# A change to a kernel

A Trainium2 kernel in Tile. Each change is traced through the code before it is run; then its result is given, and at the end why.

## The inputs

From the reference program:

~~~python
D_MODEL = 1024
BATCH = 1
SEQ = 1024
DEPTH = 2
EPS = 1e-6
ROPE_THETA = 10000.0
MASK_VALUE = -1e30
DN_HEADS = 4
DN_DK = 128
DN_DV = 128
DN_CONV = 4
DN_CHUNK = 64
SC_CHANNELS = 512
SC_CONV = 3
HG_HEADS = 4
HG_DK = 128
HG_DV = 128
HG_CHUNK = 64
SWA_PATTERNS = ((128, 1), (512, 4), (2048, 16))
SWA_HEADS = 4
SWA_DH = 128
FFN_HIDDEN = -(-8 * D_MODEL // (3 * 256)) * 256
DN_W = DN_HEADS * DN_DK
DN_VW = DN_HEADS * DN_DV
AB_SPLITS = (2 * DN_W + DN_VW, DN_VW, DN_HEADS, DN_HEADS, SC_CHANNELS, SC_CHANNELS, SC_CHANNELS)
AB_IN = sum(AB_SPLITS)
AB_OUT = DN_VW + SC_CHANNELS
HG_W = HG_HEADS * HG_DK
HG_VW = HG_HEADS * HG_DV
SWA_W = len(SWA_PATTERNS) * SWA_HEADS * SWA_DH
CD_SPLITS = (HG_W, HG_W, HG_VW, HG_VW, SWA_W, SWA_W, SWA_W)
CD_IN = sum(CD_SPLITS)
CD_OUT = HG_VW + SWA_HEADS * SWA_DH
N_EVEN = (DEPTH + 1) // 2
N_ODD = DEPTH // 2
kernel_name = 'hybrid_deltanet_shortconv_hgrn2_dilated_swa'
_drawn_inputs = setup_inputs
def setup_inputs(seed: int = 0) -> dict:
    key = jax.random.key(seed)
    keys = iter(jax.random.split(key, 24))
    f32 = jnp.float32
    def dense(shape, fan_in):
        return jax.random.normal(next(keys), shape, f32) * (fan_in ** -0.5)
    def gain(shape):
        return 1.0 + 0.02 * jax.random.normal(next(keys), shape, f32)
    x = jax.random.normal(next(keys), (BATCH, SEQ, D_MODEL), f32)
    norm_mix_g = gain((DEPTH, D_MODEL))
    norm_ffn_g = gain((DEPTH, D_MODEL))
    norm_final_g = gain((D_MODEL,))
    ab_w_in = dense((N_EVEN, D_MODEL, AB_IN), D_MODEL)
    dn_conv_w = dense((N_EVEN, DN_CONV, 2 * DN_W + DN_VW), DN_CONV)
    dn_a_log = jnp.log(jax.random.uniform(next(keys), (N_EVEN, DN_HEADS), f32, 1.0, 16.0))
    dt = jnp.exp(jax.random.uniform(next(keys), (N_EVEN, DN_HEADS), f32, math.log(1e-3), math.log(1e-1)))
    dn_dt_bias = dt + jnp.log(-jnp.expm1(-dt))
    dn_norm_g = gain((N_EVEN, DN_DV))
    sc_conv_w = dense((N_EVEN, SC_CONV, SC_CHANNELS), SC_CONV)
    ab_w_out = dense((N_EVEN, AB_OUT, D_MODEL), AB_OUT)
    cd_w_in = dense((N_ODD, D_MODEL, CD_IN), D_MODEL)
    hg_lower_bounds = 0.1 * jax.random.normal(next(keys), (N_ODD, HG_W), f32)
    hg_norm_g = gain((N_ODD, HG_DV))
    cd_w_out = dense((N_ODD, CD_OUT, D_MODEL), CD_OUT)
    ffn_w_gate = dense((DEPTH, D_MODEL, FFN_HIDDEN), D_MODEL)
    ffn_w_up = dense((DEPTH, D_MODEL, FFN_HIDDEN), D_MODEL)
    ffn_w_down = dense((DEPTH, FFN_HIDDEN, D_MODEL), FFN_HIDDEN)
    return {'x': x, 'norm_mix_g': norm_mix_g, 'norm_ffn_g': norm_ffn_g, 'norm_final_g': norm_final_g,
            'ab_w_in': ab_w_in, 'dn_conv_w': dn_conv_w, 'dn_a_log': dn_a_log, 'dn_dt_bias': dn_dt_bias,
            'dn_norm_g': dn_norm_g, 'sc_conv_w': sc_conv_w, 'ab_w_out': ab_w_out,
            'cd_w_in': cd_w_in, 'hg_lower_bounds': hg_lower_bounds, 'hg_norm_g': hg_norm_g,
            'cd_w_out': cd_w_out, 'ffn_w_gate': ffn_w_gate, 'ffn_w_up': ffn_w_up, 'ffn_w_down': ffn_w_down}
def setup_inputs(seed=0):
    import zlib
    import numpy as np
    out = dict(_drawn_inputs(seed))
    spreads = {}
    factors = {'norm_ffn_g': 3.262, 'norm_final_g': 2.998, 'dn_norm_g': 7.178, 'hg_norm_g': 8.0}
    for name, (base, spread) in spreads.items():
        noise = np.random.default_rng([zlib.crc32(name.encode()), seed]).standard_normal(out[name].shape)
        drawn = base * np.exp(spread * noise) if base else spread * noise
        out[name] = jnp.asarray(drawn.astype(out[name].dtype))
    for name, factor in factors.items():
        out[name] = (out[name] * factor).astype(out[name].dtype)
    return out
~~~

## The kernel

This version passes the check below. Parts that the changes do not touch are left out, as marked.

~~~python
from contextlib import ExitStack
import numpy as np
import concourse.bass as bass
import concourse.tile as tile
from concourse import mybir
from concourse._compat import with_exitstack
F32 = mybir.dt.float32
F32R = mybir.dt.float32r
I32 = mybir.dt.int32
AF = mybir.ActivationFunctionType
ALU = mybir.AluOpType
PSUM = bass.MemoryType.PSUM
DRAM = bass.MemoryType.DRAM
MULT, ADD, SUB, MAX, MIN = ALU.mult, ALU.add, ALU.subtract, ALU.max, ALU.min
P = 128
T_LEN = 1024
DM = 1024
KT = DM // P
NH = 2
HT = 512
ALL = slice(0, HT)
EPS = 1e-6
NEG = -1e30
NF = 22
# ... lines 25 to 30 stand in the diff
LV_SMALL = (1, 2, 4, 8, 16)
CX = 3 * P + P + 96
# ... lines 33 to 35 left out
    for layer in range(2):
        n += [("g", layer, f) for f in range(NF)] + [("u", layer, f) for f in range(NF)]
    return {k: i for i, k in enumerate(n)}
W_AT = weight_chunks()
@with_exitstack
def hybrid_trunk_kernel(ctx: ExitStack, tc: tile.TileContext, x_t, w_all, w_down, w_ba, vecs, c_f, c_i, c_rope, out):
    nc = tc.nc
    V, S, G, T = nc.vector, nc.scalar, nc.gpsimd, nc.tensor
    dma = nc.sync.dma_start
    def pool(name, side="left", space=None):
# ... lines 46 to 52 left out
    ring = ctx.enter_context(pool("ring", side="right"))
    const = ctx.enter_context(pool("const", side="right"))
    ps = ctx.enter_context(pool("ps", space=PSUM))
    dr = ctx.enter_context(pool("dr", space=DRAM))
# ... lines 57 to 69 left out
    def psg():
        return ps.tile([P, HT], F32, tag="g", name="psg", bufs=2)
    def psu():
        return ps.tile([P, HT], F32, tag="u", name="psu", bufs=3)
    def psm():
        return ps.tile([P, HT], F32, tag="m", name="psm", bufs=3)
    def split(hi, lo, src, eng=V):
        S.copy(hi, src)
        eng.tensor_tensor(lo, src, hi.bitcast(F32), op=SUB)
    def unit():
        return ring.tile([P, 2, DM], F32R, tag="w", name="w", bufs=4)
    def wload(*names, ahead=0):
        us = []
        for n in names:
            us.append(unit())
            raw = ring.tile([P, DM], F32, tag="raw", name="raw", bufs=2)
# ... lines 86 to 89 left out
    def wk(w, i):
        return tuple(w[i][:, z, :].rearrange("p (k c) -> p k c", k=KT) for z in range(2))
    def mm3(o, terms, first=True, last=True, **kw):
# ... lines 93 to 99 left out
    def proj(w, hn, order=range(KT), o=None, first=True, last=True):
        o = psu() if o is None else o
        mm3(o, [(w[0][:, k, :], w[1][:, k, :], hk(hn, 0, k), hk(hn, 1, k)) for k in order], first, last)
        return o
    def quarter(pool_=None, name="hn"):
        p, n = (hnp, 8) if pool_ is None else (pool_, 6)
        return tuple(p.tile([P, KH, HT], F32R, tag="hn", name=name + "hl"[z], bufs=n) for z in range(2))
# ... lines 107 to 109 left out
        def __init__(self, es):
            self.hp = es.enter_context(pool("trunk", side="right"))
            self.short = es.enter_context(ExitStack())
            self.p = self.short.enter_context(pool("tmp", side="right"))
            self.h = {}
            self.acc, self.sq = {}, {}
        def tmp(self, tag, shape=(HT,), bufs=1, dt=F32):
            return self.p.tile([P] + list(shape), dt, tag=tag, name=tag, bufs=bufs)
        def begin(self, half, src, ds=range(KT)):
# ... lines 119 to 126 left out
        def piece(self, half, d, eng=None, cols=ALL, n=None, alone=True):
# ... lines 128 to 141 left out
        def sums(self, half, cols=ALL):
# ... lines 143 to 155 left out
        def inverse(self, st, rows, n):
            T.transpose(st[:, P:P + n * 32], rows, ident[0:n * 32, 0:n * 32])
            v = self.tmp("v4", (4,), 2)[:, 0:n]
            V.tensor_copy(v, st[:, P:P + n * 32:32])
            return self.power(v)
# ... lines 161 to 164 left out
        def rms(self, half, cols=ALL):
            return self.inverse(*self.sums(half, cols))
# ... lines 167 to 185 left out
        def scale(self, half, row, pb, ks=range(KT)):
            for k in ks:
                h = self.at(half, k)
                V.scalar_tensor_tensor(h, h, vec[:, row + k:row + k + 1], pb, op0=MULT, op1=MULT)
        def norm(self, half, row, dg=None):
# ... lines 191 to 196 left out
    def splits(q, src, ks=((0, 2), (2, 4)), eng=V):
# ... lines 198 to 200 left out
        pb = tr.spread(dg)
        b11, b21 = quarter(), quarter()
# ... lines 203 to 207 left out
    class Up:
        def __init__(self, layer, left):
            self.layer, self.left, self.n = layer, left, 0
            self.hid = dr.tile([NH, NF, P, HT], F32, name=f"hid{layer}")
            self.ts = dr.tile([4, NF // 2, P, HT], F32, name=f"ts{layer}")
            self.sums_d = dr.tile([4, P, ND], F32, name=f"sd{layer}")
            self.tiles, self.mid, self.blocks, self.block = {}, {}, 0, None
            self.units = {f: {} for f in range(NF)}
# ... lines 216 to 225 stand in the diff
            i = self.n - 9
            return self.right.tile([P, 2, DM], F32R, tag=f"w{i % 6}", name="w", bufs=1) if i >= 0 and i % 6 < 2 else unit()
        def part(self, f, src, left, right, later=None, u=None):
            u = u or self.take()
# ... lines 230 to 236 left out
        def named(self, f, u, left, right):
            v = u.rearrange("p z (k c) -> p z k c", k=KT)
            for i, n in enumerate((left, right)):
                if n:
                    self.units[f][n] = tuple(v[:, z, i * KH:(i + 1) * KH] for z in range(2))
        def sums(self, a, b):
            s = self.left.tile([P, DM], F32, tag="s", name="ws", bufs=1)
            G.tensor_tensor(s[:, HT:], b[:, :HT], b[:, HT:], op=ADD)
            G.tensor_tensor(s[:, :HT], s[:, HT:], a[:, :HT], op=SUB)
            return s
        def sums_late(self, a, b, s):
            G.tensor_tensor(b[:, :HT], a[:, :HT], b[:, :HT], op=SUB)
            G.tensor_tensor(a[:, HT:], a[:, HT:], s[:, :HT], op=SUB)
        def part_a(self, f, a):
            self.part(f, a, "a11", "a12")
        def part_b(self, f, s):
            self.part(f, s, "s2", "s1")
        def part_c(self, f, b):
            self.part(f, b, "s3", "a22")
        def part_d(self, f, a):
            self.part(f, a, None, "s4")
        def prod(self, o, f, name, b, first=True, last=True, ks=range(KH)):
            w = self.units[f][name]
            mm3(o, [(w[0][:, k, :], w[1][:, k, :], b[0][:, k, :], b[1][:, k, :]) for k in ks], first, last,
                skip_group_check=True)
        def p1(self, f, b):
            self.x[f] = psu()
            self.prod(self.x[f], f, "a11", b)
        def p2(self, f, b, y):
            self.y[f] = y
            self.prod(y, f, "a12", b)
        def snap(self, f):
            g = self.g1[f] = self.gate()
            S.copy(g, self.x[f])
            return g
        def add11(self, f, g):
            V.tensor_tensor(g, g, self.y.pop(f), op=ADD)
# ... lines 274 to 277 left out
        def scratch(self, name):
            return self.snaps.tile([P, HT], F32, tag="kl", name=name, bufs=6)
        def p5(self, f, t1, z):
            self.z[f] = z
            self.prod(z, f, "s1", t1)
        def kept(self, left, name):
            if left:
                return self.scratch(name)
            return self.right.tile([P, HT], F32, tag="kr", name=name, bufs=2)
        def p6(self, f, t2):
            self.prod(self.x[f], f, "s2", t2, first=False)
            s = self.u2[f] = self.kept(f < 3, "u2")
            S.copy(s, self.x[f])
        def p7(self, f, t3):
            self.prod(self.x[f], f, "s3", t3, first=False)
        def add22(self, f):
            c = self.c22[f] = self.kept(f >= 3, "c22")
            S.copy(c, self.x[f])
            V.tensor_tensor(c, c, self.z[f], op=ADD)
# ... lines 297 to 354 left out
        def prepared(self, f, src, left, right, u=None):
            todo = []
            self.part(f, src, left, right, todo.append, u)
            return todo[0]
# ... lines 359 to 414 left out
        def last_pair(self, b11, b21, b22, t1, t2, t3, t4, hx):
# ... lines 416 to 418 left out
                return self.left.tile([P, DM], F32, tag="spare", name="raw", bufs=1)
            def other():
                return self.left.tile([P, DM], F32, tag="s", name="raw", bufs=1)
            def turn():
                return ring.tile([P, DM], F32, tag="raw", name="raw", bufs=2)
# ... lines 424 to 429 left out
                q = (p or hnp).tile([P, KH, HT], F32R, tag="hn", name="hidq", bufs=6 if p else 8)
# ... lines 431 to 483 left out
            self.end(f, t4, b22)
        def turn(self, tr, row, b11, b21, hx, close, left, right):
            def sub(eng, dst, x, y):
                eng.tensor_tensor(dst, x, y, op=SUB)
# ... lines 488 to 499 stand in the diff
            self.named(1, xu, "s2", "s1")
            self.part_a(0, g0)
            self.part_a(1, ga)
            self.part_a(2, w2)
# ... lines 504 to 506 left out
            low = self.prepared(0, s, "s2", "s1")
# ... lines 508 to 532 left out
            def high(t, src, cs=(lo, hi)):
                for c in cs:
                    S.copy(t[0][:, c, :], src[:, c, :])
            def rest(t, src):
                for c in (lo, hi):
                    sub(V, t[1][:, c, :], src[:, c, :], t[0][:, c, :].bitcast(F32))
# ... lines 539 to 596 left out
            low = self.prepared(3, a, "a11", "a12")
            self.end(0, t4, b22)
            low()
            s = self.sums(a, b)
            self.w3 = a, b, s
# ... lines 602 to 607 stand in the diff
        places = iter("hhxxxx" "hhhhxx" "hhxxxx" "hhhhxx" "hhxxxx" "xxhhhh")
        x = [up.bank, psm(), psm(), psm()]
        z = [psg(), psg(), psu(), psu()]
        def weights(src, n):
            w = unit()
            raw = ring.tile([P, DM], F32, tag="raw", name="raw", bufs=2)
# ... lines 614 to 619 left out
            q = p.tile([P, KH, HT], F32R, tag="hn", name="hidq", bufs=b)
# ... lines 621 to 624 left out
        def add(half, d, o, cols=ALL, done=True):
# ... lines 626 to 652 left out
        b1, b2 = slice(0, NK), slice(NK, NF)
# ... lines 654 to 662 left out
        for n, (w_src, _, banks, new, then) in enumerate(products):
# ... lines 664 to 710 left out
    def mixer_ab(hn, rb, hp, tr, first, later, second, close, wba):
# ... lines 712 to 722 left out
        tri, turn = masks[:, 0, :], masks[:, 1, :]
# ... lines 724 to 726 left out
        def lead(o, half, carry=None):
# ... lines 728 to 734 left out
        sums = psm()
# ... lines 736 to 752 left out
        def terms(i, ks, wz, hz, first=False, last=False):
# ... lines 754 to 758 left out
        terms(0, (0,), 0, 0, first=True)
# ... lines 760 to 762 left out
        terms(1, ka, 0, 0, first=True)
# ... lines 764 to 771 left out
        parts = tr.sums(0)
        os3.append(proj(wk(wvz, 0), hn[0], (0,), last=False))
        r = tr.inverse(*parts)
        u, raw = later
        S.copy(u[:, 0, :], raw)
        wvz.append(u)
        proj(wk(wvz, 0), hn[0], (1, 2, 3), os3[2], first=False, last=False)
        pb = tr.spread(r)
        proj(wk(wvz, 0), hn[0], range(KH, KT), os3[2], first=False)
# ... lines 781 to 795 left out
        proj(wk(wqk, 1), hn[1], range(1, KT), early[1, 1], first=False)
# ... lines 797 to 799 left out
        with ExitStack() as es:
# ... lines 801 to 880 left out
                        cs = fil.tile([P, 2 + T_LEN], F32, tag="cs", name="cs", bufs=1)
# ... lines 882 to 908 left out
            if True:
# ... lines 910 to 984 left out
                def step(u, i):
# ... lines 986 to 988 left out
                    elif k == "A" and waiting:
                        chunk_mats(*waiting.pop(0))
                for u in range(8):
# ... lines 992 to 1006 left out
                    waiting.append((h, half, kk, v))
# ... lines 1008 to 1229 left out
            work, left = small(), [0]
            def tick():
                left[0] -= 1
                if left[0] < 1:
                    left[0] = next(work, 1000)
            with tc.manual_schedule(engines={mybir.EngineType.PE}):
                left[0] = next(work)
# ... lines 1237 to 1243 stand in the diff
        scr_g = dr.tile([NH, 4, P, HT], F32, name="scr_g")
        SCALE = P ** -0.5
        with ExitStack() as es:
            def tl(tag, shape=(HT,), bufs=1):
                return wp.tile([P] + list(shape), F32, tag=tag, name=tag, bufs=bufs)
            def hl(tag, shape=(HT,), bufs=1):
                return hp.tile([P] + list(shape), F32, tag=tag, name=tag, bufs=bufs)
            def c4(ap):
                return ap.rearrange("p (c t) -> p c t", c=4)
            def v_rows(w, tick, dst, tts=range(8)):
                v = [u.rearrange("p z (k e) -> p z k e", k=KH) for u in w]
                for tt in tts:
                    half, j = divmod(tt, 4)
                    o = psu()
                    t = slice(j * P, (j + 1) * P)
                    mm3(o[:, 0:256], [(hk(hn[half], 0, k)[:, t], hk(hn[half], 1, k)[:, t], v[k // KH][:, 0, k % KH],
# ... lines 1260 to 1265 stand in the diff
            raw = vec[:, R_LB:R_LB + 4]
            V.tensor_tensor(e, raw, raw, op=SUB)
            S.activation(e, e, AF.Exp)
            V.reciprocal(s2, e)
# ... lines 1270 to 1275 left out
            G.memset(attn, 0.0)
            st, carry = hl("st", (3, P)), hl("carry", (P,))
            vts, raws = {}, {}
            def hgrn_v(pair, w, tick, tts=range(8)):
# ... lines 1280 to 1285 stand in the diff
            def hgrn_w(h):
# ... lines 1287 to 1304 stand in the diff
                t = hl("t", bufs=1)
                S.activation(t, b, AF.Exp, scale=-1.0)
# ... lines 1307 to 1335 left out
                def take(lev, od):
                    V.copy_predicated(ac, ci[:, lev, None, :].to_broadcast([P, 4, 32]), c4(od))
# ... lines 1338 to 1427 left out
                o = psg()
                for c in range(4):
                    T.transpose(o[:, c * P:(c + 1) * P], os_[:, c, :], ident)
                go = hl("e4", (4, P), 3)
# ... lines 1432 to 1454 stand in the diff
                def part(o, tt, ks):
                    t = slice(tt % 4 * P, tt % 4 * P + P)
                    mm3(o, [(hk(hn[tt // 4], 0, k)[:, t], hk(hn[tt // 4], 1, k)[:, t], v[k // 2][:, 0, k % 2],
                             v[k // 2][:, 1, k % 2]) for k in ks], ks[0] == 0, ks[-1] == KT - 1)
# ... lines 1459 to 1462 left out
                for tts in ((0, 1, 2), (3,), (4,), (5, 6, 7)):
                    os_ = [psu() for _ in tts]
                    for ks in ((range(0, 2), range(2, 4), range(4, 6), range(6, 8)) if len(tts) > 1 else (range(KT),)):
                        for tt, o in zip(tts, os_):
                            part(o, tt, ks)
# ... lines 1468 to 1491 stand in the diff
                sv = scr_v[p][:, h * P:(h + 1) * P]
                if p == 0:
                    dma(vp, sv.rearrange("(j i) d -> i j d", i=P))
                elif p == 1:
                    s4 = sv.rearrange("(b i r) d -> i b r d", b=2, r=4)
# ... lines 1497 to 1506 left out
            class Attend:
                def __init__(self, h, p, q, k, vp):
                    self.h, self.p, self.q, self.k, self.vp = h, p, q, k, vp
                    self.tiles = [1 + ((p == 0 and j > 0) or (p == 1 and j % 2 == 1)) for j in range(8)]
                    self.sc, self.pt, self.po = {}, {}, None
                    self.st = tl("stat", (8, 2), 3)
                def blocks(self, n):
                    a = 0
                    for j in (2 * n, 2 * n + 1):
                        m = self.tiles[j]
                        yield j, j % 4, m, slice(a, a + m * P)
                        a += m * P
                def scores(self, n):
                    if self.p == 2:
# ... lines 1521 to 1528 stand in the diff
                        nm = self.st[:, j, 0:1]
                        V.tensor_tensor_reduce(s[:, z], o[:, z], mk, -SCALE, 3e38, ADD, MIN, nm)
# ... lines 1531 to 1541 stand in the diff
                        z = slice(j * 64, (j + 1) * 64)
                        nm = self.st[:, j, 0:1]
                        V.tensor_tensor_reduce(s[:, z], o[:, z], swam2, -SCALE, 3e38, ADD, MIN, nm)
                        S.activation(s[:, z], s[:, z], AF.Exp, scale=-1.0, bias=nm, accum_out=self.st[:, j, 1:2])
# ... lines 1546 to 1606 left out
            def combine(h, g, ol, sums):
# ... lines 1608 to 1634 left out
                yield
                o = psu()
                for j in range(4):
                    T.transpose(o[:, j * P:(j + 1) * P], t[0][:, j, 0:P], ident)
# ... lines 1639 to 1645 stand in the diff
                    h, half = divmod(u, 2)
                    while have_c[0] <= h or have_v[0] <= h // 2:
# ... lines 1648 to 1664 stand in the diff
                        line[1][0].flip(line[1][1])
                    if line[0]:
                        line[0][0].outputs(line[0][1])
                    late[:] = [c for c in late if next(c, late) is None]
                    line = [line[1], nxt]
                    busy[0] = any(line) or bool(late)
# ... lines 1671 to 1717 stand in the diff
    mes = ExitStack()
    hp = mes.enter_context(pool("mix"))
    dma(vec, vecs)
    tr.begin(0, x_t[0], (0,))
    hn = [[quarter(), quarter()] for _ in range(NH)]
# ... lines 1723 to 1725 left out
        hi, lo = hk(hn[half], 0, d), hk(hn[half], 1, d)
        S.activation(hi, x, AF.Copy, scale=g)
        V.scalar_tensor_tensor(lo, x, g, hi.bitcast(F32), op0=MULT, op1=SUB)
    def second(step, r=[]):
# ... lines 1730 to 1741 left out
        u, raw = unit(), ring.tile([P, DM], F32, tag="raw", name="raw", bufs=2)
# ... lines 1743 to 1750 left out
    E = mybir.EngineType
    ordered = ExitStack()
    ordered.enter_context(tc.manual_schedule(engines={E.PE, E.DVE, E.Activation}))
    V.memset(rb[1], 0.0)
    warm = psg()
    for _ in range(4):
# ... lines 1757 to 1766 left out
    u, raw = w0
# ... lines 1768 to 1771 left out
    first = [[u], []]
    first[0].append(arrived(*w1))
    w0, w1 = coming(("ab", 8)), coming(("ab", 12))
    ring.tile([P, 24], F32, name="pad")
# ... lines 1776 to 1787 left out
        pb = tr.spread(dg)
# ... lines 1789 to 1792 left out
    def gain(half, d, cols=ALL):
        h = tr.at(half, d)[:, cols]
        S.activation(h, h, AF.Copy, scale=vec[:, R_FIN + d:R_FIN + d + 1])
    def scaled(half, cols, pb):
        for a, b in ((0, 4), (4, 6), (6, 8)) if cols.stop < HT else ((0, 2), (2, 4), (4, 6), (6, 8)):
            h = tr.h[half][a // KH][:, a % KH:a % KH + b - a, cols]
            V.tensor_tensor(h, h, pb[:, None, :].to_broadcast([P, b - a, pb.shape[1]]), op=MULT)
            dma(out[half, a:b, :, cols].rearrange("k p t -> p k t"), h)
    for layer in range(2):
# ... lines 1802 to 1811 stand in the diff
        for half in range(NH):
            steps = out_proj(("abo", "cdo")[layer], cat[layer][half], tr, residual[half],
                             (4, 5, 6, 7, 0, 1, 2, 3), half, hp)
            for d, _ in enumerate(steps):
                if half == 1 and d == 1:
                    dg = tr.rms(0)
                if half == 1 and d == 2:
                    b1 = norm_first(tr, row, dg)
# ... lines 1820 to 1826 left out
        es = ExitStack()
        nxt = []
# ... lines 1829 to 1850 left out
        hn, residual = nxt, hd[1]
# ... lines 1852 to 1871 left out
    rope = np.zeros((P, 2, T_LEN), np.float32)
# ... lines 1873 to 1878 left out
    ab, cd = i["ab_w_in"][0], i["cd_w_in"][0]
    cd = cols(cd, 52)
# ... lines 1881 to 1884 left out
    for layer in range(2):
        blocks += [cols(i["ffn_w_gate"][layer], NF), cols(i["ffn_w_up"][layer], NF)]
    w_all = np.concatenate(blocks, axis=0)
# ... lines 1888 to 1898 left out
def kernel(**inputs):
# ... lines 1900 to 1904 left out
    for i, a in enumerate(laid_out({k: np.asarray(v) for k, v in inputs.items()})):
        arrays[f"in_{i}_dram"] = a
        args.append(nc.dram_tensor(f"in_{i}_dram", a.shape, mybir.dt.from_np(a.dtype), kind="ExternalInput").ap())
    args.append(nc.dram_tensor("out_0_dram", (NH, KT, P, HT), F32, kind="ExternalOutput").ap())
# ... lines 1909 to 1913 left out
~~~

## The check

Each version is built for the chip and then run in the instruction-level simulator with its race detector on. The run must end, and the outputs must be finite and agree with the reference within bounds. A version can fail by a data race, a semaphore race, a deadlock, NaN or inf, wrong values, a read of memory that it has not written, or a refusal by the build. The simulator fills memory that was never written with NaN and refuses most reads of bytes that still belong to an earlier tile. Tile gives a tile its slot at its first write; tiles of one tag take their slots in the order in which the code first writes them, while other ready work may be reordered; a deadlock over slots is found when the kernel is built. The race detector takes semaphore waits and drains, with what follows from them, as order. Queue order serves between TensorE's matmuls and transposes, except in the row-tile case below; on another engine it does not order a compute instruction's write after an earlier compute instruction's read, whatever the distance. It also counts as data races, when nothing orders them, two engines on one PSUM bank and 32-partition quadrant, reads included; two matmuls from different row tiles of one tiling mode into one bank and quadrant; and two Pool instructions in which different Q7 cores both read or both write the same 16 partitions, the cores being counted from each operand's start partition. A wait on an engine's compute instruction covers its earlier compute instructions. Most reads of SBUF or PSUM bytes last written under another tensor's name are refused, padding included.

## Change 1, to the kernel above

~~~diff
--- before.py
+++ after.py
@@ -25,6 +25,7 @@
 KH = KT // 2
 ND = 4 * (NF // 2) * P
 SB = 256
+PATTERNS = (1, 2, 0)
 VGROUPS = ((8, 2), (10, 2), (40, 4), (44, 4), (48, 4))
 R_MIX, R_FFN, R_FIN, R_CONV, R_SC, R_DNG, R_HGG, R_LB, R_ADT, R_END = 0, 16, 32, 40, 88, 100, 101, 102, 106, 114
 C_ID, C_DIA, C_SEL, C_SWA, C_SW2, C_TRI, C_DM, C_RM, C_END = 0, 128, 160, 168, 424, 552, 680, 808, 1320
@@ -216,10 +217,12 @@
             self.x, self.y, self.z, self.u2, self.g1, self.c22 = {}, {}, {}, {}, {}, {}
             self.snaps = self.right = None
             self.late, self.lead, self.lead_w = [], [], []
+        def source(self, kind, f):
+            return w_all[W_AT[kind, self.layer, f]]
         def raw(self, kind, f, spare=False):
             t = self.left.tile([P, DM], F32, tag="spare", name="raw", bufs=1) if spare else \
                 ring.tile([P, DM], F32, tag="raw", name="raw", bufs=2)
-            dma(t, w_all[W_AT[kind, self.layer, f]])
+            dma(t, self.source(kind, f))
             return t
         def take(self):
             self.n += 1
@@ -488,12 +491,12 @@
             xa = hx.tile([P, 2, DM], F32, tag="hn", name="xa", bufs=6)
             xu = hx.tile([P, 2, DM], F32R, tag="hn", name="xu", bufs=6)
             for i, kind in enumerate("gu"):
-                dma(xa[:, i, :], w_all[W_AT[kind, self.layer, 1]])
+                dma(xa[:, i, :], self.source(kind, 1))
             ga, sa = xa[:, 0, :], xa[:, 1, :]
             w2 = self.raw("g", 2, True)
             u0, g0 = (ring.tile([P, DM], F32, tag="raw", name="raw", bufs=2) for _ in range(2))
-            dma(g0, w_all[W_AT["g", self.layer, 0]])
-            dma(u0, w_all[W_AT["u", self.layer, 0]])
+            dma(g0, self.source("g", 0))
+            dma(u0, self.source("u", 0))
             V.tensor_tensor(sa[:, HT:], sa[:, :HT], sa[:, HT:], op=ADD)
             sub(V, sa[:, :HT], sa[:, HT:], ga[:, :HT])
             split(xu[:, 0, :], xu[:, 1, :], sa)
@@ -602,6 +605,271 @@
             self.gate11(2)
             self.end(1, t4, b22)
             self.block_load()
+            return b22, t3, t4
+    class Local(Up):
+        def __init__(self, left):
+            self.left, self.n = left, 0
+            self.qk = [dr.tile([2, P, T_LEN], F32, name=f"qk{f}") for f in range(12)]
+            self.b12 = dr.tile([P, KH, HT], F32, name="b12")
+            self.units = {f: {} for f in range(13)}
+            self.x, self.y, self.z, self.u2, self.g1, self.c22 = {}, {}, {}, {}, {}, {}
+            self.snaps = self.right = None
+            self.adds, self.stores = [], []
+        def source(self, kind, f):
+            p, h = PATTERNS[f // 4], f % 4
+            return w_all[W_AT["cd", (16 if kind == "g" else 28) + p * 4 + h]]
+        def take(self):
+            self.n += 1
+            if self.n >= 9 and (self.n - 9) % 5 == 0:
+                return self.right.tile([P, 2, DM], F32R, tag="w", name="w", bufs=1)
+            return unit()
+        def block(self, name="c"):
+            return self.right.tile([P, HT], F32, tag="c", name=name, bufs=3)
+        def rope(self, f, i, half, c, src=None):
+            src = c if src is None else src
+            r = (None, 4, 16)[PATTERNS[f // 4]]
+            t = slice(half * HT, (half + 1) * HT)
+            sw = self.right.tile([P, HT], F32, tag="sw", name="sw", bufs=2)
+            S.copy(sw[0:64], src[64:128])
+            S.copy(sw[64:128], src[0:64])
+            G.tensor_tensor(sw, sw, self.table[:, 1, t], op=MULT)
+            self.flush()
+            c = self.block() if c is None else c
+            V.tensor_tensor(c, src, self.table[:, 0, t], op=MULT)
+            def add():
+                z = self.right.tile([P, HT], F32, tag="z", name="z", bufs=3)
+                a, b, d = c, sw, z
+                if r:
+                    a, b = (y.rearrange("p (i r) -> p i r", r=r) for y in (a, b))
+                    d = d.rearrange("p (r i) -> p i r", r=r)
+                V.tensor_tensor(d, a, b, op=ADD)
+                self.stores.append(lambda: dma(self.qk[f][i, :, t], z))
+            self.adds.append(add)
+        def flush(self):
+            if self.stores:
+                self.stores.pop(0)()
+            if self.adds:
+                self.adds.pop(0)()
+        def rope11(self, f):
+            self.rope(f, 0, 0, self.g1.pop(f))
+        def rope22(self, f):
+            self.rope(f, 1, 1, self.c22.pop(f))
+        def add22(self, f):
+            c = self.c22[f] = self.block()
+            S.copy(c, self.x[f])
+            V.tensor_tensor(c, c, self.z[f], op=ADD)
+        def kept(self, left, name):
+            return self.scratch(name)
+        def end21(self, f, t4):
+            x = self.x[f]
+            self.prod(x, f, "a22", t4, first=False)
+        def rope21(self, f):
+            x = self.x.pop(f)
+            self.rope(f, 1, 0, None, x)
+        def end12(self, f, b22):
+            z = self.z[f]
+            self.prod(z, f, "s4", b22, first=False)
+            del self.units[f]
+        def add12(self, f):
+            h = self.u2[f]
+            V.tensor_tensor(h, h, self.z.pop(f), op=ADD)
+        def rope12(self, f):
+            self.rope(f, 0, 1, self.u2.pop(f))
+        def run(self, tr, row, b11, b21, hx, close, left, right):
+            E = mybir.EngineType
+            with tc.manual_schedule(engines={E.PE, E.DVE, E.Activation, E.Pool, E.SP}):
+                b22, t3, t4 = self.turn(tr, row, b11, b21, hx, close, left, right)
+                t1, t2 = self.t12
+                for f in range(3, 12):
+                    self.pair(f, b11, b21, b22, t1, t2, t3, t4)
+                self.add22(11)
+                self.end21(11, t4)
+                self.rope22(11)
+                self.rope21(11)
+                for i, raw in enumerate(self.back):
+                    c = slice(2 * i, 2 * i + 2)
+                    split(t1[0][:, c, :], t1[1][:, c, :], raw.rearrange("p (k t) -> p k t", k=2))
+                self.end12(11, b22)
+                self.add12(11)
+                self.rope12(11)
+                while self.adds or self.stores:
+                    self.flush()
+            return [t1, b22], self.lead_w
+        def pair(self, f, b11, b21, b22, t1, t2, t3, t4):
+            n = f + 1
+            last = n == 12
+            self.p1(f, b11)
+            self.add22(f - 1)
+            if not last:
+                an = self.raw("g", n, n % 3 == 1)
+            else:
+                raws = [ring.tile([P, DM], F32, tag="raw", name="raw", bufs=2),
+                        self.left.tile([P, DM], F32, tag="spare", name="raw", bufs=1)]
+                for raw, j in zip(raws, (4, 0)):
+                    dma(raw, w_all[W_AT["cd", j]])
+            self.part_c(f, self.b)
+            self.rope22(f - 1)
+            self.p2(f, b21, psm())
+            g = self.snap(f)
+            if f in (3, 4):
+                self.rope11(2) if f == 3 else self.rope12(1)
+            self.end21(f - 1, t4)
+            self.add11(f, g)
+            self.rope11(f)
+            self.end12(f - 1, b22)
+            self.rope21(f - 1)
+            self.part_d(f, self.a)
+            if not last:
+                bn = self.raw("u", n, n % 3 == 2)
+            self.p6(f, t2)
+            self.add12(f - 1)
+            if not last:
+                self.part_a(n, an)
+            self.rope12(f - 1)
+            self.p5(f, t1, psg())
+            if f == 3:
+                self.rope12(0)
+            if not last:
+                s = self.sums(an, bn)
+                self.part_b(n, s)
+                self.sums_late(an, bn, s)
+                self.a, self.b = an, bn
+            else:
+                self.lead_w = [unit(), unit()]
+                for u, raw in zip(self.lead_w, raws):
+                    split(u[:, 0, :], u[:, 1, :], raw)
+                self.back = [ring.tile([P, DM], F32, tag="raw", name="raw", bufs=2) for _ in range(2)]
+                for i, raw in enumerate(self.back):
+                    dma(raw.rearrange("p (k t) -> p k t", k=2), self.b12[:, 2 * i:2 * i + 2, :])
+            self.p7(f, t3)
+        def turn(self, tr, row, b11, b21, hx, close, left, right):
+            def sub(eng, dst, x, y):
+                eng.tensor_tensor(dst, x, y, op=SUB)
+            xa = hx.tile([P, 2, DM], F32, tag="hn", name="xa", bufs=6)
+            xu = hx.tile([P, 2, DM], F32R, tag="hn", name="xu", bufs=6)
+            for i, kind in enumerate("gu"):
+                dma(xa[:, i, :], self.source(kind, 1))
+            ga, sa = xa[:, 0, :], xa[:, 1, :]
+            w2 = self.raw("g", 2, True)
+            u0, g0 = (ring.tile([P, DM], F32, tag="raw", name="raw", bufs=2) for _ in range(2))
+            dma(g0, self.source("g", 0))
+            dma(u0, self.source("u", 0))
+            V.tensor_tensor(sa[:, HT:], sa[:, :HT], sa[:, HT:], op=ADD)
+            sub(V, sa[:, :HT], sa[:, HT:], ga[:, :HT])
+            split(xu[:, 0, :], xu[:, 1, :], sa)
+            self.named(1, xu, "s2", "s1")
+            self.part_a(0, g0)
+            self.part_a(1, ga)
+            self.part_a(2, w2)
+            s = self.sums(g0, u0)
+            sub(G, u0[:, :HT], g0[:, :HT], u0[:, :HT])
+            sub(G, g0[:, HT:], g0[:, HT:], s[:, :HT])
+            low = self.prepared(0, s, "s2", "s1")
+            self.p1(0, b11)
+            parts = tr.sums(1)
+            y = self.y[0] = psg()
+            self.prod(y, 0, "a12", b21, last=False, ks=(0,))
+            dg = tr.inverse(*parts)
+            low()
+            self.prod(y, 0, "a12", b21, first=False, ks=(1, 2, 3))
+            pb = tr.spread(dg)
+            self.p1(1, b11)
+            self.p2(1, b21, psg())
+            self.p1(2, b11)
+            self.p2(2, b21, psm())
+            tr.short.close()
+            self.snaps = left("snaps")
+            (a0, b0), (a1, b1) = tr.h[0], tr.h[1]
+            lo, hi = slice(0, 2), slice(2, 4)
+            t1, b22 = quarter(name="t1"), quarter(name="b22")
+            t2, t3, t4 = quarter(hx, "t2"), quarter(hx, "t3"), quarter(hx, "t4")
+            self.t12 = t1, t2
+            def comb(t, dst, x, y, between=lambda: None):
+                for c in (lo, hi):
+                    sub(V, dst[:, c, :], x[:, c, :], y[:, c, :])
+                    high(t, dst, (c,))
+                    if c is lo:
+                        between()
+            def high(t, src, cs=(lo, hi)):
+                for c in cs:
+                    S.copy(t[0][:, c, :], src[:, c, :])
+            def rest(t, src):
+                for c in (lo, hi):
+                    sub(V, t[1][:, c, :], src[:, c, :], t[0][:, c, :].bitcast(F32))
+            tr.scale(1, row, pb, (0,))
+            g = [self.snap(0)]
+            low = self.prepared(0, u0, "s3", "a22")
+            s = self.left.tile([P, DM], F32, tag="s", name="ws", bufs=1)
+            sub(G, s[:, HT:], ga[:, HT:], sa[:, :HT])
+            tr.scale(1, row, pb, (1, 2, 3))
+            dma(self.b12, a1)
+            comb(t1, a0, a1, a0)
+            low()
+            u1 = self.raw("u", 1)
+            tr.scale(1, row, pb, range(KH, KT))
+            low = self.prepared(0, g0, None, "s4")
+            low()
+            u2 = self.raw("u", 2)
+            sub(G, u1[:, :HT], ga[:, :HT], u1[:, :HT])
+            rest(t1, a0)
+            self.p5(0, t1, psm())
+            self.p5(1, t1, psm())
+            g.append(self.snap(1))
+            comb(t2, a0, b1, a0)
+            rest(t2, a0)
+            self.add11(0, g[0])
+            g.append(self.snap(2))
+            high(b22, b1)
+            V.tensor_tensor(sa[:, HT:], u2[:, :HT], u2[:, HT:], op=ADD)
+            sub(V, sa[:, :HT], sa[:, HT:], w2[:, :HT])
+            low = self.prepared(2, sa, "s2", "s1")
+            sub(G, w2[:, HT:], w2[:, HT:], sa[:, :HT])
+            sub(G, u2[:, :HT], w2[:, :HT], u2[:, :HT])
+            self.p6(0, t2)
+            comb(t3, a1, b1, a1, low)
+            self.p6(1, t2)
+            rest(t3, a1)
+            self.p5(2, t1, psg())
+            low = self.prepared(1, u1, "s3", "a22")
+            comb(t4, b0, b0, a0, low)
+            self.p6(2, t2)
+            rest(t4, b0)
+            rest(b22, b1)
+            close()
+            self.right = right("local")
+            us = self.take()
+            self.table = self.right.tile([P, 2, T_LEN], F32, name="rope")
+            dma(self.table, c_rope)
+            self.p7(0, t3)
+            self.add22(0)
+            self.p7(1, t3)
+            self.add22(1)
+            self.add11(1, g[1])
+            low = self.prepared(1, s, None, "s4", us)
+            low()
+            self.add11(2, g[2])
+            a = self.raw("g", 3)
+            self.end21(0, t4)
+            self.rope11(0)
+            self.end12(0, b22)
+            self.part(2, u2, "s3", "a22")
+            b = self.raw("u", 3)
+            self.part(2, w2, None, "s4")
+            self.rope21(0)
+            self.add12(0)
+            self.part(3, a, "a11", "a12")
+            s = self.sums(a, b)
+            self.end21(1, t4)
+            self.rope22(0)
+            self.end12(1, b22)
+            self.part_b(3, s)
+            self.sums_late(a, b, s)
+            self.rope21(1)
+            self.add12(1)
+            self.rope22(1)
+            self.p7(2, t3)
+            self.a, self.b = a, b
+            self.rope11(1)
             return b22, t3, t4
     def down(layer, up, tr, hx, hr, src, step, after):
         NK = NF // 2
@@ -1237,7 +1505,7 @@
                 short_conv(tick)
                 for _ in work:
                     pass
-    def mixer_cd(hn, hp, second, close):
+    def mixer_cd(hn, hp, qkd, wf):
         catd = cat[1]
         scr_v = dr.tile([3, T_LEN, HT], F32, name="scr_v")
         scr_o = dr.tile([4, 2, T_LEN, 132], F32, name="scr_o")
@@ -1260,6 +1528,7 @@
                                        v[k // KH][:, 1, k % KH]) for k in range(KT)])
                     dst(tt, o[:, 0:256])
                     tick(0.5)
+            wp = es.enter_context(pool("swa", side="right"))
             lb, omlb = hl("lb", (4,)), hl("omlb", (4,))
             es2 = hl("lbe", (8,))
             e, s2 = es2[:, 0:4], es2[:, 4:8]
@@ -1280,6 +1549,8 @@
                 def put(tt, o):
                     half, j = divmod(tt, 4)
                     if j == 0:
+                        while pair and done_c[0] < 3 + half:
+                            next(hg_chain)
                         vts[pair, half] = hl(f"vt{half}", (4, 256))
                     S.copy(vts[pair, half][:, j, :], o)
                 v_rows(w, tick, put, tts)
@@ -1287,18 +1558,24 @@
                 return wload(("cd", 4 + h), ("cd", h))
             def hgrn_vw(pair):
                 return wload(("cd", 8 + pair * 2), ("cd", 9 + pair * 2))
+            def halves_of(w, half, tick):
+                o = proj(w, hn[half], range(KH), last=False)
+                tick(0.5)
+                return proj(w, hn[half], range(KH, KT), o, first=False)
             def hgrn_fq(h, w, tick, halves=range(NH)):
                 for half in halves:
+                    while done_c[0] < 2 * h + half - 2:
+                        next(hg_chain)
                     b, q = raws[h, half] = hl("b", bufs=3), hl("q", bufs=3)
-                    o = proj(wk(w, 0), hn[half])
+                    o = halves_of(wk(w, 0), half, tick)
                     with tc.high_priority(offset=200):
                         V.tensor_scalar(b, o, -44.0, None, op0=MAX)
-                    tick(1)
-                    o = proj(wk(w, 1), hn[half])
+                    tick(0.5)
+                    o = halves_of(wk(w, 1), half, tick)
                     S.activation(q, o, AF.Tanh, scale=0.5)
                     with tc.high_priority(offset=200):
                         V.scalar_tensor_tensor(q, q, 1.0, o, op0=ADD, op1=MULT)
-                    tick(1)
+                    tick(0.5)
             def hgrn(h, half, states):
                 b, q = raws[h, half]
                 kk = hl("kk", bufs=2)
@@ -1432,23 +1709,19 @@
                 V.tensor_scalar(go, c4(o), vec[:, R_HGG:R_HGG + 1], 0.5, op0=MULT, op1=MULT)
                 dma(scr_g[half, h].rearrange("p (c t) -> p c t", c=4), go)
                 yield
-            def hgrn_gates():
+            def hgrn_gates(tick):
                 ws = [wload(("cd", 12 + 2 * i), ("cd", 13 + 2 * i)) for i in range(2)]
-                for half in range(NH):
-                    for h in range(4):
-                        oc = hl("e4", bufs=3)
+                for h in range(4):
+                    for half in range(NH):
+                        while done_c[0] <= 2 * h + half:
+                            next(hg_chain, None)
+                        oc = hl("oc", bufs=2)
                         dma(oc, scr_g[half, h])
-                        xg = hl("e4", bufs=3)
-                        S.activation(xg, proj(wk(ws[h // 2], h % 2), hn[half]), AF.Tanh, scale=0.5)
+                        xg = hl("xg", bufs=2)
+                        S.activation(xg, halves_of(wk(ws[h // 2], h % 2), half, tick), AF.Tanh, scale=0.5)
                         V.scalar_tensor_tensor(xg, xg, 1.0, oc, op0=ADD, op1=MULT)
                         dma(catd[half][h], xg)
-                        yield
-            def in_order(p, half, ap):
-                if p == 0:
-                    return ap[:, half * HT:(half + 1) * HT]
-                if p == 1:
-                    return ap.rearrange("p (r i) -> p i r", r=4)[:, half * P:(half + 1) * P, :]
-                return ap.rearrange("p (r i) -> p i r", r=16)[:, half * 32:(half + 1) * 32, :]
+                        tick(0.5)
             def swa_v(p, tick):
                 w = wload(*(("cd", 40 + p * 4 + i) for i in range(4)))
                 v = [u.rearrange("p z (k e) -> p z k e", k=2) for u in w]
@@ -1468,24 +1741,16 @@
                         tick(0.75 if len(tts) > 1 else 1)
                     for tt, o in zip(tts, os_):
                         put(tt, o)
-            def swa_qk(h, p, tick):
-                w = wload(("cd", 16 + p * 4 + h), ("cd", 28 + p * 4 + h))
-                r = (None, 4, 16)[p]
+            def swa_qk(h, p):
                 qk = [tl("q", (T_LEN,), 2), tl("k", (T_LEN,), 2)]
-                for half in range(NH):
-                    s = slice(half * HT, (half + 1) * HT)
-                    for i, z in enumerate(qk):
-                        o = proj(wk(w, i), hn[half])
-                        sw = tl("sw", bufs=2)
-                        S.copy(sw[0:64], o[64:128])
-                        S.copy(sw[64:128], o[0:64])
-                        d = in_order(p, half, z)
-                        V.tensor_tensor(sw, sw, rope[:, 1, s], op=MULT)
-                        V.tensor_tensor(o, o, rope[:, 0, s], op=MULT)
-                        if p:
-                            o, sw = (y.rearrange("p (i r) -> p i r", r=r) for y in (o, sw))
-                        V.tensor_tensor(d, o, sw, op=ADD)
-                        tick(1)
+                src = qkd[PATTERNS.index(p) * 4 + h]
+                dma(qk[1], src[1])
+                if p < 2:
+                    dma(qk[0], src[0])
+                else:
+                    for b in range(2):
+                        dma(qk[0].rearrange("p (r b i) -> p b r i", b=2, i=32)[:, b],
+                            src[0].rearrange("p (b r i) -> p b r i", b=2, i=32)[:, b])
                 return qk
             def values(h, p):
                 vp = tl("vp", (8, P), 2)
@@ -1521,8 +1786,13 @@
                         return self.short_scores() if n == 0 else None
                     o = psm()
                     for j, jj, m, z in self.blocks(n):
-                        T.matmul(o[:, z], self.q[:, j * P:(j + 1) * P], self.k[:, (j - m + 1) * P:(j + 1) * P],
-                                 start=True, stop=True)
+                        if self.p:
+                            q, k = (y.rearrange("p (b r i) -> p r b i", b=2, r=4)[:, j // 2] for y in (self.q, self.k))
+                            T.matmul(o[:, z].rearrange("p (b i) -> p b i", b=m), q[:, j % 2, :], k[:, 0:m, :],
+                                     start=True, stop=True)
+                        else:
+                            T.matmul(o[:, z], self.q[:, j * P:(j + 1) * P], self.k[:, (j - m + 1) * P:(j + 1) * P],
+                                     start=True, stop=True)
                     s = self.sc[n] = tl("sc", bufs=2)
                     for j, jj, m, z in self.blocks(n):
                         mk = swam if m == 2 else swam[:, P:]
@@ -1531,11 +1801,12 @@
                         S.activation(s[:, z], s[:, z], AF.Exp, scale=-1.0, bias=nm, accum_out=self.st[:, j, 1:2])
                 def short_scores(self):
                     o = psm()
+                    k = self.k.rearrange("p (b r i) -> p r b i", b=2, r=16)
                     for j in range(8):
                         for e in range(2):
-                            t = slice(j * P + e * 64, j * P + e * 64 + 64)
-                            c = (j ^ e) * 64
-                            T.matmul(o[e * 64:(e + 1) * 64, c:c + 64], self.q[:, t], self.k[:, t],
+                            r, c = j * 2 + e, (j ^ e) * 64
+                            T.matmul(o[e * 64:(e + 1) * 64, c:c + 64].rearrange("p (b i) -> p b i", b=2),
+                                     self.q[:, r * 64:(r + 1) * 64], k[:, r],
                                      start=True, stop=True, tile_position=(0, e * 64))
                     s = self.sc = tl("sc", bufs=2)
                     for j in range(8):
@@ -1639,7 +1910,10 @@
                 go = tl("sw", bufs=2)
                 S.copy(go, o)
                 dma(catd[g][4 + h], go)
-            done_c, have_c, have_v = [0], [0], [0]
+            done_c, have_c, have_v, diag = [0], [0], [0], []
+            for i in range(2):
+                diag.append(tl(f"dp{i}", (256,)))
+                G.memset(diag[i], 0.0)
             def chain():
                 states = {}
                 for u in range(8):
@@ -1648,17 +1922,23 @@
                         yield
                     yield from hgrn(h, half, states)
                     done_c[0] = u + 1
-            ready, late, diag = [], [], []
+            late, wanted, heads = [], [], []
+            def head():
+                h, p = wanted.pop(0)
+                heads.append([Attend(h, p, *swa_qk(h, p), values(h, p)), 0])
             def local():
                 line = [None, None]
                 while True:
                     nxt = None
-                    if ready:
-                        a, n = ready[0]
-                        nxt = (a, n)
-                        ready[0][1] += 1
+                    if not heads and wanted:
+                        head()
+                    if heads:
+                        a, n = nxt = tuple(heads[0])
+                        heads[0][1] += 1
+                        if n == 2 and wanted:
+                            head()
                         if n == 3:
-                            ready.pop(0)
+                            heads.pop(0)
                     if nxt:
                         nxt[0].scores(nxt[1])
                     if line[1]:
@@ -1671,47 +1951,39 @@
                     yield
             busy = [False]
             hg_chain, loc = chain(), local()
-            acc = [0.0]
+            credit = [0.0, 0.0]
             def tick(cost):
-                acc[0] += cost
-                if acc[0] >= 1:
-                    acc[0] -= 1
+                credit[0] = min(credit[0] + 1.75 * cost, 3.0)
+                credit[1] += 1.25 * cost
+                while credit[0] >= 1 and have_c[0] * 2 > done_c[0]:
+                    credit[0] -= 1
+                    next(hg_chain, None)
+                while credit[1] >= 1:
+                    credit[1] -= 1
                     next(loc)
-                    next(hg_chain, None)
-            def feed_hgrn():
-                if have_c[0] < 4 and done_c[0] >= 2 * have_c[0] - 1:
-                    hgrn_fq(have_c[0], hgrn_w(have_c[0]), tick)
-                    have_c[0] += 1
-                if have_v[0] < 2 and done_c[0] >= 4 * have_v[0]:
-                    hgrn_v(have_v[0], hgrn_vw(have_v[0]), tick)
-                    have_v[0] += 1
-            wf, wv = hgrn_w(0), hgrn_vw(0)
+            def fq(h):
+                hgrn_fq(h, hgrn_w(h), tick)
+                have_c[0] = h + 1
+            def attend(p):
+                wanted.extend((h, p) for h in range(4))
+            wv = hgrn_vw(0)
             for half in range(NH):
                 hgrn_fq(0, wf, tick, (half,))
-                if half == 0:
-                    second()
-                    close()
-                    wp = es.enter_context(pool("swa", side="right"))
-                    rope = tl("rope", (2, T_LEN))
-                    dma(rope, c_rope)
-                    for i in range(2):
-                        diag.append(tl(f"dp{i}", (256,)))
-                        G.memset(diag[i], 0.0)
                 hgrn_v(0, wv, tick, range(half * 4, half * 4 + 4))
-            have_c[0] = have_v[0] = 1
-            for p in (1, 2, 0):
-                swa_v(p, tick)
-                feed_hgrn()
-                for h in range(4):
-                    q, k = swa_qk(h, p, tick)
-                    ready.append([Attend(h, p, q, k, values(h, p)), 0])
-                    feed_hgrn()
-            gates = hgrn_gates()
-            while done_c[0] < 8:
-                next(hg_chain, None)
-            for _ in gates:
-                tick(1)
-            while ready or busy[0]:
+                have_c[0] = have_v[0] = 1
+            swa_v(1, tick)
+            attend(1)
+            fq(1)
+            fq(2)
+            hgrn_v(1, hgrn_vw(1), tick)
+            have_v[0] = 2
+            swa_v(2, tick)
+            attend(2)
+            swa_v(0, tick)
+            attend(0)
+            fq(3)
+            hgrn_gates(tick)
+            while wanted or heads or busy[0]:
                 next(loc)
     es = ExitStack()
     tr = Trunk(es)
@@ -1802,10 +2074,15 @@
         if layer == 0:
             mixer_ab(hn, rb, hp, tr, first, later, second, es.close, wba)
         else:
-            dg1 = tr.rms(1)
+            with ExitStack() as fes:
+                hx = fes.enter_context(pool("hx"))
+                loc = Local(fes.enter_context(pool("sums")))
+                b1 = hn[0]
+                h1, wf = loc.run(tr, R_MIX + KT, *b1, hx, es.close, lambda n: fes.enter_context(pool(n)),
+                                 lambda n: fes.enter_context(pool(n, side="right")))
             mes = ExitStack()
             hp = mes.enter_context(pool("mix"))
-            mixer_cd(hn, hp, lambda: hn.append(tr.norm(1, R_MIX + KT, dg1)), es.close)
+            mixer_cd([b1, h1], hp, loc.qk, wf)
         es = ExitStack()
         tr = Trunk(es)
         row = R_FFN + layer * KT
~~~

### Trace

1. Hunks in order.
 - `PATTERNS = (1, 2, 0)`: a constant.
 - `source(kind, f)`: replaces the index expression in `raw` and `Up.turn`.
 - `class Local(Up)`: DRAM tiles `qk{f}` and `b12`; right pool tags `w`, `c`(3), `sw`(2), `z`(3), `rope`; left tags `s`, `spare`, `kl`(6); PSUM tags g, u, m; ring tags `w`(4), `raw`(2).
 - `mixer_cd` signature: `qkd`, `wf`. Pool `swa` opens earlier.
 - `hgrn_v`, `hgrn_fq`: loops on `done_c`. `halves_of` splits a projection.
 - `hgrn_gates`: tags `oc`(2), `xg`(2).
 - `swa_qk`: DMA loads from `qkd`. `scores`/`short_scores`: new views.
 - Driver: `wanted`, `heads`, `credit`.
 - Layer 1 driver: runs `Local`, then the mixer.

2. `source` in `Up` returns the old expression, so the FFN is unaltered. In `Local`, kind g gives blocks 16+4p+h and u gives 28+4p+h, as the removed `wload` did. `f//4` indexes `PATTERNS`, and `swa_qk` reads `PATTERNS.index(p)*4+h`. They agree.

3. Algebra. With A=[[g lo,g hi],[u lo,u hi]]: `t1`=b12-b11; `t2`=b22-t1; `t3`=b22-b12; `comb(t4, b0, b0, a0)` gives b21-t2, so adding a22·t4 is right. s1=u lo+u hi, s2=s1-g lo, s3=g lo-u lo, s4=g hi-s2. `rope21` stores i=1, half 0 and `rope12` stores i=0, half 1, which match u/half 0 and g/half 1. `sa` is rewritten for f=2 only after `s[:, HT:] = ga-sa` is taken. This closes, given normalized `tr.h[0]`; the lines of `norm` that leave it are left out.

4. Is b12 saved before `a1` becomes t3? `dma(self.b12, a1)` stands after scales (0,) and (1,2,3), and before `comb(t3, a1, ...)`. It is read back into `back` and split into `t1` after `p5(11)`, the last t1 reader. Tile orders the DRAM tile. `[t1, b22]` is then low and high k of half 1.

5. Weight units. `take` gives a right slot at n=9,14,19,... Calls 1 to 8 are a0,a1,a2,s0,u0,g0,sa,u1; the ninth is `us`, after `self.right = right("local")`. Then 10,11 are f=2, 12,13 are f=3, and 14 is c3, needing `us` free: `end12(1)` precedes it. In the steady state each take needs the unit five earlier: c_f needs b_(f-1) (p6,p5 done), d_f needs c_(f-1) (`end21(f-1)` earlier), a_(f+1) needs d_(f-1) (`end12(f-1)` earlier), and b_(f+1) needs a_f. At f=11 one ring unit is free and `b11` is finished, so `lead_w` gets two. In the turn, `part_b(3)` needs u1's unit: `end21(1)` precedes it.

6. Raw tiles. n=4: a spare, b ring. n=5: a ring, b spare. n=6: both ring. Each earlier tile has been split by then. At f=11, `self.b` is the spare (11%3==2), yet `dma(raw, ...)` into a new `spare` comes before `part_c(f, self.b)`. Does this deadlock? The DMA waits for the old tile's release, which follows `part_c`. SP alone is held. `part_c` sits on compute queues before any later `z` write, and its unit slot comes from earlier PE work. It needs no later SP instruction. With order kept per engine there is no cycle. Whether `manual_schedule` orders engines jointly is not printed, so a residual risk stays.

7. PSUM. u holds x0,x1,x2; `p1(3)` needs x0, whose last reads are in `rope21(0)`. g: y0,y1, then z2 after `add11(0)`. m: y2,z0,z1, with y2 freed by `add11(2)` and z0 by `add12(0)` before `p2(3, psm())`. `add22` reads z before `end12` adds, and u2 is copied before `p7`. No VectorE instruction takes two PSUM inputs.

8. Rope buffers. Each `rope` writes `sw`, flushes the previous add, then writes `c`. `sw` n+2 needs add n, emitted in rope n+1, so two slots serve. `c`: c22[0], c22[1] and rope21(0)'s make three; rope21(1) comes after add flushes for two of them. `z` is stored one flush after it is written. `kl`: three g and three u2 make six (if `gate` uses that tag; its body is left out). rope11(0), then (1) and (2), free g tiles before snap(3) and p6(3). Rope calls per f: 11, 22, 21 and 12 each cover 0 to 11, with 12(0) and 12(1) made at f=3 and f=4.

9. Space. `local` is 8192 (w) + 8192 (table) + 6144 (c) + 4096 (sw) + 6144 (z) = 32768 bytes. The trunk it replaces holds two halves of 16384 = 32768, alongside the same hx, sums and snaps in `turn`. The peak does not rise above that moment. `es.close` pops trunk from the right before local is pushed. In the mixer `oc` and `xg` add 8192 bytes and `rope` leaves 8192.

10. Layouts. Each half is stored (r i), so the whole is (b r i). p=1: `(b r i) -> p r b i` at j//2, q taking j%2, k taking 0:m; the old tile j was r=j//2, block j%2. For even j, m=1 takes b=0, and odd j takes both. p=2: q is DMAed to (r b i), and `r*64` with r=2j+e equals the old `j*P+e*64`; k is `[:, r]` with b,i = 64 columns in the old order. All later steps stay inside the partition, as the Trainium skill requires of an operand (SBUF page: partitions come from dim 0 alone).

11. ScalarE swaps partition halves in `sw`, and GpSimd multiplies SBUF operands `sw` and `table` only. The Trainium skill forbids GpSimd PSUM (PSUM page), and no operand here is in PSUM. Legal.

12. Mixer loops. fq(1): needs done 0,1. fq(2): 2,3 with have_c=2. `hgrn_v(1)`: needs done 3,4 with have_c=3, have_v=1, reachable by u up to 3. fq(3): 4,5 with have_v=2. Gates drive done to 8. No build-time loop spins for ever. `b`,`q` index i reuses i-3, done when done_c ≥ i-2.

13. `have_c[0] = have_v[0] = 1` is set after half 0. Can the chain reach u=1 before `vts[0, 1]` exists? Credit starts at its cap 3; fq of half 1 costs 2, giving 3+3.5, so six steps come before the first `put`, and all of half 1 gives ten. Unit 0 must last those steps. Most `yield`s of `hgrn` are left out; roughly 130 lines with scans suggest it does. This stays a small risk.

14. Heads: a third head is made at n=2 of the second, when the first's last outputs (two steps after its n=3) are already out. Two slots of q, k and vp suffice. The final loop drains `wanted`, `heads` and `busy`. `swa_v(p)` precedes `attend(p)`, so `scr_v` is written first.

15. Weighing: no printed line shows a fault. The riskiest access is the early `spare` DMA at f=11, closed by `part_c` depending on nothing later on SP; next is the chain's early start in step 13. The forecast is that it passes.

Verdict before the run: it passes the check (chance of passing: 75 in 100).

### Result

The version passed the check.

## Why change 1 passed

A near version deadlocked:

~~~text
DeadlockException: Deadlock detected!
Tile w_13075 (needed by I-13078, InstTensorCopy from kernel.py::78) is waiting for a slot of tag 'w' (without tag= or offset=, a tile's tag is its name) of pool 'ring' (bufs=4); all of that tag's slots are held by w_12442, w_12447, w_12737, w_12742.
Tile raw_13086 (needed by I-13087, InstDMACopy from kernel.py::88) is waiting for a slot of tag 'raw' (without tag= or offset=, a tile's tag is its name) of pool 'ring' (bufs=2); all of that tag's slots are held by raw_13076, raw_13081.
[cut]
~~~

From that version to this one:

~~~diff
--- before.py
+++ after.py
@@ -1954,5 +1954,5 @@
             credit = [0.0, 0.0]
             def tick(cost):
-                credit[0] = min(credit[0] + 1.6 * cost, 3.0)
+                credit[0] = min(credit[0] + 1.75 * cost, 3.0)
                 credit[1] += 1.25 * cost
                 while credit[0] >= 1 and have_c[0] * 2 > done_c[0]:
@@ -1962,12 +1962,9 @@
                     credit[1] -= 1
                     next(loc)
-            def fq(h, halves=range(NH)):
-                if h not in fqs:
-                    fqs[h] = hgrn_w(h)
-                hgrn_fq(h, fqs[h], tick, halves)
+            def fq(h):
+                hgrn_fq(h, hgrn_w(h), tick)
                 have_c[0] = h + 1
             def attend(p):
                 wanted.extend((h, p) for h in range(4))
-            fqs = {0: wf}
             wv = hgrn_vw(0)
             for half in range(NH):
@@ -1978,16 +1975,12 @@
             attend(1)
             fq(1)
-            fq(2, (0,))
-            wv = hgrn_vw(1)
-            hgrn_v(1, wv, tick, range(4))
+            fq(2)
+            hgrn_v(1, hgrn_vw(1), tick)
             have_v[0] = 2
             swa_v(2, tick)
             attend(2)
-            hgrn_v(1, wv, tick, range(4, 8))
-            fq(2, (1,))
-            fq(3, (0,))
             swa_v(0, tick)
             attend(0)
-            fq(3, (1,))
+            fq(3)
             hgrn_gates(tick)
             while wanted or heads or busy[0]:
~~~

The fragile place is the ring's `w` tag, `bufs=4`, in the mixer. `hgrn_w` and `hgrn_vw` each load two units and `swa_v` loads four. The passing code finishes with every pair before the next load that needs its slots: `fq(2)` runs both halves, then `hgrn_v(1, hgrn_vw(1), tick)` runs all eight row tiles, and only then does `swa_v(2, tick)` load. At the start `wf` and `wv` fill all four slots, but both are fully read before `swa_v(1, tick)`.

The near version kept `fqs[2]` for `fq(2, (1,))` and `wv` for `hgrn_v(1, wv, tick, range(4, 8))`, both after `swa_v(2, tick)`. That makes 2 + 2 = 4 held units. The message agrees: `w_13075` waits while `w_12442, w_12447, w_12737, w_12742` hold the tag. The names point to two pairs, likely `fqs[2]` and `wv`, and the waiter is likely the first unit of `swa_v(2, tick)`. The held units' later readers write new `psu` tiles, whose first writes keep code order behind those of that load's consumers, so no slot frees. The `raw` wait is likely a consequence: the raw tiles already loaded cannot be split into a unit, so they are not released. The rule comes from the message and the check: all slots of a tag held by tiles whose readers still to come cannot run before the waiting write.

On a chip. No chip run of this version is shown, and a pass in the simulator leaves that open.

The trace in hindsight. The forecast was right. Step 13 miscounts: `min(credit[0] + 1.75 * cost, 3.0)` applies the cap before any credit is spent, so the first tick of half 1 adds nothing to the stored 3. Each tick of cost 0.5 adds 0.875, so five steps, not six, come before the first `put` of half 1, and all of half 1 gives nine, not ten. The error overstates the early start, so its conclusion is unharmed. Steps 5 and 12 came nearest to deciding it: step 5 counts `w` slots only inside `Local`, and step 12 tests only the `done_c` loops. No step counts the ring units held across the mixer's calls, which is what the near version broke. Step 3 rested on the left-out lines of `norm`, step 8 on the body of `gate`, step 13 on the yields of `hgrn`, and step 6 on the unseen ordering of `manual_schedule`. The pass settles steps 6 and 13 for this schedule: neither the early `spare` DMA nor the chain's early start broke the build or the run.

To carry over. When a mixer's weight loads are moved or split between call halves, count the ring units whose readers come after each further load, together with the units which that load needs at once, against the tag's `bufs`; two pairs held over a load fill four slots.
